# A change to a kernel

A Trainium2 kernel in raw Bass. Each change is traced through the code before it is run; then its result is given, and at the end why.

## The inputs

From the reference program:

~~~python
D_MODEL = 1024
BATCH = 1
SEQ = 256
DEPTH = 1
ATTN_HEAD_DIM = 64
ATTN_HEADS = D_MODEL // ATTN_HEAD_DIM
ATTN_KV_HEADS = ATTN_HEADS // 4
ATTN_GROUP = ATTN_HEADS // ATTN_KV_HEADS
WINDOW = 128
MLSTM_HEADS = 8
MLSTM_V_DIM = D_MODEL // MLSTM_HEADS
MLSTM_QK_DIM = MLSTM_V_DIM // 2
MLSTM_CHUNK = 64
CONV_WIDTH = 4
GATE_SOFTCAP = 15.0
D_FF = ((8 * D_MODEL // 3 + 127) // 128) * 128
FFN_RESIDUAL_WEIGHT = 0.5
NORM_EPS = 1e-6
SZ_AQ = ATTN_HEADS * ATTN_HEAD_DIM
SZ_AK = ATTN_KV_HEADS * ATTN_HEAD_DIM
SZ_AV = ATTN_KV_HEADS * ATTN_HEAD_DIM
SZ_MQ = MLSTM_HEADS * MLSTM_QK_DIM
SZ_MK = MLSTM_HEADS * MLSTM_QK_DIM
SZ_MV = MLSTM_HEADS * MLSTM_V_DIM
SZ_MO = MLSTM_HEADS * MLSTM_V_DIM
SZ_MI = MLSTM_HEADS
SZ_MF = MLSTM_HEADS
SZ_GATES = 2 * D_MODEL
F_OFFSET = SPLIT_POINTS[7]
IN_WIDTH = SPLIT_POINTS[8] + SZ_GATES
MEM_TOKENS = 256
EPS = 1e-6
GLA_HEADS = 4
GLA_DK = 64
GLA_DV = 128
GLA_GATE_RANK = 16
GLA_GATE_NORM = 16.0
GLA_CHUNK = 64
MLA_HEADS = 8
MLA_V = 64
def setup_inputs(seed=0):
    out = dict(first_inputs(seed))
    for name, value in second_inputs(seed + 1).items():
        if name != "x":
            out[name + "_2"] = value
    return out
def setup_inputs(seed=0):
    import zlib
    import numpy as np
    out = dict(_drawn_inputs(seed))
    spreads = {}
    factors = {'attn_sinks': 7.427,
     'mlstm_head_norm': 2.941,
     'norm_mix_2': 3.087,
     'gla_gate_b_2': 2.87,
     'gla_out_norm_2': 7.546,
     'mla_q_a_norm_2': 8.0,
     'mla_kv_a_norm_2': 8.0,
     'mla_q_norm_2': 8.0,
     'mla_k_norm_2': 8.0,
     'norm_xa_2': 8.0,
     'norm_mem_2': 8.0,
     'xa_q_norm_2': 8.0,
     'xa_k_norm_2': 8.0,
     'norm_ffn_2': 13.47,
     'ffn_conv_b_2': 18.749}
    for name, (base, spread) in spreads.items():
        noise = np.random.default_rng([zlib.crc32(name.encode()), seed]).standard_normal(out[name].shape)
        drawn = base * np.exp(spread * noise) if base else spread * noise
        out[name] = __import__('jax').numpy.asarray(drawn.astype(out[name].dtype))
    for name, factor in factors.items():
        out[name] = (out[name] * factor).astype(out[name].dtype)
    return out
~~~

## The kernel

This version passes the check below. Parts that the changes do not touch are left out, as marked.

~~~python
import numpy as np
import concourse.bass as bass
from concourse import mybir
from contextlib import ExitStack
P = 128
T = 256
TB = T // P
D = 1024
DC = D // P
FF = 2816
FC = FF // P
FP = FC // 2
# ... lines 13 to 21 left out
V_FFN1, V_MIX, V_FFN2, V_FINAL, V_MIX2, V_XA, V_MEM, V_FFN3 = 0, 8, 16, 24, 32, 40, 48, 56
# ... lines 23 to 27 left out
V_FIN32 = 248
I_AQ, I_AK, I_AV, I_MQK, I_MV, I_MO, I_MI, I_G = 0, 1024, 1280, 1536, 2560, 3584, 4608, 4624
J_Q, J_K, J_V, J_ALR, J_OG, J_CQ, J_CKV, J_PE = 0, 256, 512, 1024, 1040, 1552, 1808, 1936
STAGES = [("f1u", 22, 22), ("f1d", 8, 4), ("wq", 4, 4), ("wkv", 2, 2), ("wmqk", 4, 4), ("wmv", 4, 4),
# ... lines 32 to 85 left out
def build(nc, A, consts, out):
    f32, f32r, i32 = mybir.dt.float32, mybir.dt.float32r, mybir.dt.int32
    ALU, ACT = mybir.AluOpType, mybir.ActivationFunctionType
    MUL, ADD, SUB, MAX, MIN = ALU.mult, ALU.add, ALU.subtract, ALU.max, ALU.min
    SLAB0, ACC0, SLABS = first_numbers()
    ctx = ExitStack()
    with ctx:
# ... lines 93 to 95 left out
        def S(name):
            name = SHARED.get(name, (name, 0))[0]
            if name not in sems:
                sems[name] = ctx.enter_context(nc.semaphore("s_" + name))
            return sems[name]
        def signal(name, count):
            return S(name), SHARED.get(name, (name, 0))[1] + count
# ... lines 103 to 105 left out
        xT = sb("xT", [P, DC, T])
        ah = sb("ah", [P, DC, T], f32r)
        al = sb("al", [P, DC, T], f32r)
        xn = sb("xn", [P, DC, T])
        sq = sb("sq", [P, 4, 512])
# ... lines 111 to 152 left out
        with ExitStack() as sc:
# ... lines 154 to 176 left out
            with ExitStack() as s2:
                bh = sb("bh", [P, DC, T], f32r, scope=s2)
                bl = sb("bl", [P, DC, T], f32r, scope=s2)
                ch = sb("ch", [P, DC, T], f32r, scope=s2)
                cl = sb("cl", [P, DC, T], f32r, scope=s2)
                mgb = sb("mgb", [P, 512], scope=s2)
                mgs = sb("mgs", [P, 512], scope=s2)
        with ExitStack() as sc:
# ... lines 185 to 218 left out
            with ExitStack() as s1:
                mh = sb("mh", [P, DC, T], f32r, scope=s1)
                ml = sb("ml", [P, DC, T], f32r, scope=s1)
# ... lines 222 to 236 left out
        def col(n, lo=0, hi=P):
            return vec[lo:hi, n:n + 1]
        def pairs(t, j):
            return t[:, 2 * j:2 * j + 2, :].rearrange("p c t -> p (c t)")
        def rpair(t, j):
            return t[:, :, :].rearrange("p c t -> p (c t)")[:, bass.ds(j * 512, 512)]
        def f(ap):
            return ap.bitcast(f32)
# ... lines 245 to 262 left out
        def looped(eng, n, body, peel=False):
            if peel:
                body(0, False)
            if n > 2:
                with eng.Fori(1 if peel else 0, n - 1) as i:
                    body(i, False)
            else:
                for i in range(1 if peel else 0, n - 1):
                    body(i, False)
            body(n - 1, True)
# ... lines 273 to 292 left out
        def split_hi(act, s, i=0):
            if s >= SLABS:
                return
            loaded(act, s, i)
            slot = s % 2
            if s in EXTRA:
                slab_used(act, s - 2)
                todo = parts(EXTRA[s], wh, slot)
                for n, (d, r) in enumerate(todo):
                    ins = nc.scalar.activation(d, r, ACT.Copy)
                ins.then_inc(S("w_hi"), 2)
                return
            nk, nw = shape_of(s)
            for half, (a, b) in enumerate(halves(nk)):
                if s >= 2:
                    slab_used(act, s - 2, i, half if shape_of(s - 2) == (nk, nw) and s - 2 not in EXTRA else 1)
                nc.scalar.activation(wh[:, slot, a * nw:b * nw], raw[:, slot, a * nw:b * nw],
                                     ACT.Copy).then_inc(S("w_hi"), 1)
        def split_lo(dve, s, i=0):
            if s >= SLABS:
                return
            slot = s % 2
            if s in EXTRA:
                dve.wait_ge(*signal("w_hi", 2 * s + 2))
                for (d, r), (h, _) in zip(parts(EXTRA[s], wl, slot), parts(EXTRA[s], wh, slot)):
                    ins = nc.vector.tensor_tensor(d, r, f(h), SUB)
                ins.then_inc(S("w_lo"), 2)
                return
            nk, nw = shape_of(s)
            for half, (a, b) in enumerate(halves(nk)):
                dve.wait_ge(*signal("w_hi", 2 * s + half + 1 + 4 * i))
                nc.vector.tensor_tensor(wl[:, slot, a * nw:b * nw], raw[:, slot, a * nw:b * nw],
                                        f(wh[:, slot, a * nw:b * nw]), SUB).then_inc(S("w_lo"), 1)
        block = ctx.enter_context(nc.Block())
        @block.sync
        def _(sp):
# ... lines 329 to 332 left out
            def load(s, i, src, kind=None):
                if s >= 2:
                    sp.wait_ge(*signal("w_lo", 2 * s - 2 + 4 * i))
                nk, nw = shape_of(s)
# ... lines 337 to 344 left out
                sp.dma_start(d, src).then_inc(S(f"raw{s % 2}"), 16)
            def many(name, w, first):
                s0, count = SLAB0[name], dict((n, c) for n, c, _ in STAGES)[name]
                def body(i):
                    for r in range(2):
                        load(s0 + r, i, w[:, :, bass.ds(first + i * 512 + r * 256, 256)])
# ... lines 351 to 379 left out
            def feed_forward(up, down, gate_w, up_w, down_w):
                g = gate_w.rearrange("(k p) c -> p k c", p=P)
                u = up_w.rearrange("(k p) c -> p k c", p=P)
                s0 = SLAB0[up]
                if s0 == 0:
                    load(0, 0, g[:, :, 0:256])
                    load(1, 0, u[:, :, 0:256])
                    sp.dma_start(cst[:, 256:C_ALL], consts[:, 256:C_ALL]).then_inc(S("consts"), 16)
                    gains_and_biases()
                with sp.Fori(1 if s0 == 0 else 0, FP) as i:
                    for r, w in ((0, g), (1, u)):
                        sp.wait_ge(*signal("w_lo", 2 * (s0 + r) - 2 + 4 * i))
                        d = raw[:, (s0 + r) % 2, 0:2048].rearrange("p (k c) -> p k c", k=8)
                        sp.dma_start(d, w[:, :, bass.ds(i * 256, 256)]).then_inc(S(f"raw{(s0 + r) % 2}"), 16)
                d = down_w.rearrange("(k p) c -> p k c", p=P)
                s0 = SLAB0[down]
                with sp.Fori(0, 4) as i:
                    for r in range(2):
                        load(s0 + r, i, d[:, 11 * r:11 * r + 11, bass.ds(i * 256, 256)])
# ... lines 399 to 434 left out
        def _(pe):
            mm = nc.tensor.matmul
            def normed_input(st):
                return lambda k: k % 2 == 0 and pe.wait_ge(*signal(st + "_lo", k // 2 + 1))
# ... lines 439 to 460 left out
            def open_acc(n, i=0):
                if n >= 2:
                    acc_freed(pe, n - 2, i)
            def product(s, i, nk, n, xh, xl, k0=0, first=True, last=True, tokens=False,
                        before=None):
                o, slot = L[n % 2], s % 2
                for half, (ka, kb) in enumerate(halves(nk)):
                    lo_ready(pe, s, i, half)
                    for k in range(ka, kb):
                        if before is not None:
                            before(k)
                        for m in range(2):
                            dst = o[:, m * T:(m + 1) * T]
                            st = first and k == 0 and m == 0
                            en_ = last and k == nk - 1 and m == 1
                            if tokens:
                                c = slice(k * 256, (k + 1) * 256)
                                t = slice(m * P, (m + 1) * P)
                                xa, xb = xh[:, k0 + k, t], xl[:, k0 + k, t]
                                three = ((xa, wh[:, slot, c]), (xb, wh[:, slot, c]), (xa, wl[:, slot, c]))
                            else:
                                c = slice(k * 256 + m * P, k * 256 + (m + 1) * P)
                                xa, xb = xh[:, k0 + k, :], xl[:, k0 + k, :]
                                three = ((wh[:, slot, c], xa), (wh[:, slot, c], xb), (wl[:, slot, c], xa))
                            for q, (a, b) in enumerate(three):
                                ins = mm(dst, a, b, start=st and q == 0, stop=en_ and q == 2, skip_group_check=True)
                    ins.then_inc(S("w_used"), 1)
            def opening(name, st, xh, xl, extra=None):
                s, n = SLAB0[name], ACC0[name]
                open_acc(n)
                product(s, 0, 8, n, xh, xl, before=normed_input(st))
                norm_sums(st)
                open_acc(n + 1)
                if extra is not None:
# ... lines 495 to 512 stand in the diff
                if then is not None:
                    then()
                with pe.Fori(1, FP) as i:
                    for r in range(2):
                        pe.wait_ge(free_sem(n + r), (n + r - 2) // 2 + 1 + i)
                        product(s + r, i, 8, n + r, ah, al)
                s, n = SLAB0[down], ACC0[down]
                for q in range(4):
                    open_acc(n + q)
                    for r in range(2):
                        if q == 0:
                            pe.wait_ge(*signal(up + "_hl", FP if r else 6))
                        product(s + 2 * q + r, 0, 11, n + q, hh, hl, k0=11 * r, first=r == 0, last=r == 1)
# ... lines 526 to 648 left out
            for m in range(MIX):
# ... lines 650 to 659 left out
                product(s + m, 0, 8, n + m, ah, al, tokens=4 <= m < 8,
                        before=(lambda k: k == 4 and at_transposes(u)) if odd and u < 8 else None)
# ... lines 662 to 678 left out
            def m_numerators(h):
# ... lines 680 to 687 left out
                    den = mm(Q[5][0:8, b * P:T], hot(h), sc_, start=h == 0 and b == 0, stop=h == 7 and b == 1,
                             skip_group_check=True)
# ... lines 690 to 699 stand in the diff
            for h in range(8):
                m_numerators(h)
            attention_projection(1)
            head_sums("m", sq, 8, Q[4], 0, True)
# ... lines 704 to 713 stand in the diff
            def mem_rows(k):
                if k == 4:
# ... lines 716 to 718 left out
            for k in range(2, 8):
                open_acc(n + k)
                product(s + k, 0, 8, n + k, ah, al, tokens=k in (4, 5), before=mem_rows if k == 6 else None)
                if k == 2:
                    pe.wait_ge(*signal("la_sq", 2))
                    mm(Q[3][:, 0:T], ones, sq[:, 2, 0:T], start=True, stop=False, skip_group_check=True)
                    mm(Q[3][:, 0:T], ones, sq[:, 2, T:512], start=False, stop=False, skip_group_check=True)
                    mm(Q[3][:, T:512], ones, sq[:, 3, 0:T], start=False, stop=True, skip_group_check=True).then_inc(S("la_sum"), 1)
# ... lines 727 to 857 left out
            s, n = SLAB0["wo2"], ACC0["wo2"]
            for k in range(4):
                open_acc(n + k)
                product(s + k, 0, 8, n + k, ah, al, before=None if k else lambda c: c % 2 == 0 and
                        pe.wait_ge(*signal("go_lo" if c < 4 else "lo_lo", c // 2 % 2 + 1)))
            opening("xq", "n6", mh, ml)
            head_sums("xx", sq, 8, Q[1], 0, True)
            spread("xf", 0, 8, Q[2:4], lambda j: (pe.wait_ge(*signal("xx_r", 1)),
                                                       j >= 2 and pe.wait_ge(*signal("xf_use", j - 1))))
            pe.wait_ge(*signal("xf_use", 4))
            in_turn(2, *attention("xa", [2, 2],
# ... lines 869 to 876 stand in the diff
                    if b == 0:
                        acc_freed(pe, ACC0["f3d"] + 2 * g)
                        acc_freed(pe, ACC0["f3d"] + 2 * g + 1)
                    for c in range(4):
                        ins = nc.tensor.transpose(Q[2 * b + g][:, c * P:(c + 1) * P],
                                                  xT[:, 4 * g + c, b * P:(b + 1) * P], ident)
                    ins.then_inc(S("res_ps"), 1)
# ... lines 884 to 900 stand in the diff
                    A_(root[:, 0:4], vv[:, 0:4], ACT.Sqrt).then_inc(S(st + "_sd"), 1)
                else:
                    act.wait_ge(*signal(st + "_ss", 1))
                    A_(root[:, 0:2], Q[0][:, T:T + 2], ACT.Sqrt, bias=eps).then_inc(S(st + "_sd"), 1)
            def from_accs(name):
                n = ACC0[name]
                return lambda e, j: acc_freed(e, n + j)
            def stage_loop(name, nslabs, evac, st=None):
                s, n = SLAB0[name], ACC0[name]
                def body(i, last):
                    for r in range(2):
                        if last and r == 1:
# ... lines 913 to 931 stand in the diff
                    else:
                        acc_freed(act, n, i)
                        A_(sil[:, :], sil[:, :], ACT.Silu).then_inc(S(up + "_si"), 1)
                    if last:
                        split_hi(act, s + 2 * i + 3)
                    else:
                        split_hi(act, s + 3, i)
                    acc_freed(act, n + 1, i)
                    A_(rpair(hh, i), hid[:, :], ACT.Copy).then_inc(S(up + "_hh"), 1)
# ... lines 941 to 953 stand in the diff
                        act.wait_ge(*signal(st + "_mx", 4 * u + h + 1))
                        w = units[u] * P
                        A_(prob[:, u % 2, h, 0:w], prob[:, u % 2, h, 0:w], ACT.Exp, bias=rmx[:, u % 2, h:h + 1],
                           scale=-1.0, accum_out=rsm[:, u % 2, h:h + 1]).then_inc(S(st + "_ex"), 1)
# ... lines 958 to 982 left out
            def small(dst, src):
                act.dma_start(dst, src).then_inc(S("small_in"), 16)
# ... lines 985 to 994 left out
            def sines():
# ... lines 996 to 1003 stand in the diff
                name, v, dst, k = ("wmo", V_BMO, sigo, m - 8) if m < 12 else ("wg", V_BG, gate, m - 12)
                acc_freed(act, ACC0[name] + k)
                for half in range(2):
                    c = 2 * k + half
                    ins = A_(dst[:, c, :], stmp[:, k % 2, half * T:(half + 1) * T], ACT.Sigmoid, bias=col(v + c))
                ins.then_inc(S("sig"), 1)
            exps, transposed = attention("at", [1, 2] * 4, prob1, probT1, sinks=True)
            s_mix = SLAB0["wmqk"]
            for m in range(MIX):
                u, odd = divmod(m, 2)
                split_hi(act, s_mix + m + 1)
# ... lines 1015 to 1020 left out
                if m == 1:
# ... lines 1022 to 1024 left out
                    A_(ti[:, T:512], Q[4][0:8, T:512], ACT.Tanh, bias=bif[:, 3:4], scale=1.0 / 15).then_inc(S("if_use"), 1)
                    act.wait_ge(*signal("if_use", 1))
                    A_(lse[:, :], ti[:, T:512], ACT.Exp, scale=-15.0).then_inc(S("m_e"), 1)
                    act.wait_ge(*signal("m_e", 1))
                    A_(lse[:, :], lse[:, :], ACT.Ln, bias=1.0).then_inc(S("m_e"), 1)
                elif m == 17:
                    act.wait_ge(*signal("conv", 32))
# ... lines 1032 to 1037 left out
            def m_weights(j):
                act.wait_ge(*signal("m_D", 4 * j + 4))
                v = wm[:, 2 * j:2 * j + 2, :]
                A_(v, v, ACT.Exp, scale=-1.0).then_inc(S("m_w"), 1)
# ... lines 1042 to 1044 left out
            for j in range(4):
                act.wait_ge(*signal("at_yo", 2 * j + 2))
                A_(pairs(ah, j), pairs(aq, j), ACT.Copy).then_inc(S("at_hi"), 1)
# ... lines 1048 to 1053 left out
            for j in range(4):
                act.wait_ge(*signal("m_nu", j + 1))
                A_(sq[:, j, :], pairs(xn, j), ACT.Square).then_inc(S("m_hs"), 1)
            split_hi(act, s + 3)
            act.wait_ge(*signal("m_v", 1))
            A_(gm[:, :], gm[:, :], ACT.Sqrt, bias=eps[0:8, :]).then_inc(S("m_sd"), 1)
            split_hi(act, s + 4)
            for j in range(4):
                act.wait_ge(*signal("mo_y", j + 1))
                A_(pairs(bh, j), pairs(xn, j), ACT.Copy).then_inc(S("mo_hi"), 1)
            s = SLAB0["pm"]
            for k in range(4):
# ... lines 1066 to 1079 stand in the diff
                    A_(sq[:, 2, :], pairs(cq, 0), ACT.Square).then_inc(S("la_sq"), 1)
                    acc_freed(act, n + 1)
                    A_(sq[:, 3, 0:T], ckv[:, :], ACT.Square).then_inc(S("la_sq"), 1)
                    A_(kr[64:96, 1, :], kpe[64:96, :], ACT.Square).then_inc(S("kpe_sq"), 1)
                elif k == 3:
                    act.wait_ge(*signal("la_sum", 1))
                    A_(sq[:, 0, 0:T], Q[3][:, 0:T], ACT.Sqrt, bias=eps, scale=1.0 / 256)
                    A_(sq[:, 0, T:512], Q[3][:, T:512], ACT.Sqrt, bias=eps, scale=1.0 / P).then_inc(S("la_sd"), 1)
                elif k == 4:
                    act.wait_ge(*signal("la_n", 3))
                    A_(cqh[:, 0:2, :], cq[:, :, :], ACT.Copy).then_inc(S("la_hi"), 1)
                    A_(cqh[:, 2, :], ckv[:, :], ACT.Copy).then_inc(S("la_hi"), 1)
                elif k == 5:
# ... lines 1093 to 1095 left out
                    A_(lg[:, :], lg[:, :], ACT.Exp, scale=-1.0).then_inc(S("gl_l"), 1)
                    act.wait_ge(*signal("gl_l", 2))
                    A_(lg[:, :], lg[:, :], ACT.Ln, bias=1.0).then_inc(S("gl_l"), 1)
                elif k == 6:
# ... lines 1100 to 1102 left out
                    A_(lg[:, :], cum[:, :], ACT.Exp, scale=1.0 / 16).then_inc(S("gl_e"), 1)
                    act.wait_ge(*signal("gl_e", 1))
                    act.wait_ge(*signal("gl_d", 1))
                    A_(cum[:, :], cum[:, :], ACT.Exp, scale=-1.0 / 16).then_inc(S("gl_e"), 1)
                    A_(zg[:, :], zg[:, :], ACT.Exp, scale=-1.0 / 16).then_inc(S("gl_e"), 1)
                elif k == 7:
                    acc_freed(act, n + 6)
                    A_(pairs(sog, 0), stmp[:, 0, :], ACT.Silu).then_inc(S("sog"), 1)
            slab_used(act, s + 7)
            split_hi(act, SLAB0["xk0"])
            for j in range(4):
# ... lines 1114 to 1117 left out
                A_(sq[:, j, :], Q[2 + j][:, :], ACT.Square, scale=1.0 / 32).then_inc(S("n7_sq"), 1)
            acc_freed(act, n + 7)
            A_(pairs(sog, 1), stmp[:, 1, :], ACT.Silu).then_inc(S("sog"), 1)
# ... lines 1121 to 1128 left out
            A_(ketok[:, :, :].rearrange("p b c -> p (b c)"), Q[1][:, :], ACT.Copy).then_inc(S("gl_ketok"), 1)
            for j in range(4):
                acc_freed(act, ACC0["ukv"] + j)
                A_(xn[0:64, 2 * j:2 * j + 2, :], kh[0:64, 2 * j:2 * j + 2, :], ACT.Square).then_inc(S("mk_hs"), 1)
            norm_root("n7")
            act.wait_ge(*signal("mk_ss", 1))
            A_(r8[:, :], Q[4][0:8, :], ACT.Sqrt, bias=eps[0:8, :], scale=1.0 / 96).then_inc(S("ml_sd"), 1)
            split_hi(act, SLAB0["xv"])
            split_hi(act, SLAB0["xv"] + 1)
            for j in range(2):
                act.wait_ge(*signal("gl_or", 1))
                A_(sq[:, j, :], pairs(xn, j), ACT.Square).then_inc(S("gl_hs"), 1)
            act.wait_ge(*signal("gl_ss", 1))
            A_(gs8[:, 0:T], Q[3][0:8, 0:T], ACT.Sqrt, bias=eps[0:8, :], scale=1.0 / P).then_inc(S("gl_sd"), 1)
# ... lines 1143 to 1146 left out
            split_hi(act, s)
            exps(1)
            split_hi(act, s + 1)
            transposed(1)
            exps(2)
            for j in range(2):
                act.wait_ge(*signal("go_y", j + 1))
                A_(pairs(ah, j), pairs(xn, j), ACT.Copy).then_inc(S("go_hi"), 1)
            transposed(2)
            exps(3)
            transposed(3)
# ... lines 1158 to 1166 stand in the diff
            for j in range(4):
                if j < 2:
                    acc_freed(act, ACC0["xq"] + j)
                A_(sq[:, j, :], pairs(xq, j), ACT.Square).then_inc(S("xx_hs"), 1)
            act.wait_ge(*signal("xx_ss", 1))
            A_(sx8[:, 0:T], Q[1][0:8, 0:T], ACT.Sqrt, bias=eps[0:8, :], scale=1.0 / P).then_inc(S("xx_sd"), 1)
            in_turn(2, *attention("xa", [2, 2], prob3, probT3))
# ... lines 1174 to 1181 stand in the diff
                A_(res[:, k, 0:512], Q[2 * k][:, :], ACT.Copy).then_inc(S("resa"), 1)
        @block.vector
        def _(dve):
# ... lines 1185 to 1189 left out
                dve.wait_ge(*signal("dve_step", steps[0]))
            def row_parts(r, sig, o0=0):
# ... lines 1192 to 1203 stand in the diff
                    n = 4
                    dve.wait_ge(*signal("n5_ss", 1))
                    link(V.tensor_scalar(vv[:, 2:4], Q[0][:, T:T + 2], EPS, None, ADD))
                    V.scalar_tensor_tensor(vv[:, 0:2], vv[:, 2:4], EPS, Q[0][:, T + 2:T + 4], MUL, ADD).then_inc(S("n5_v"), 1)
                dve.wait_ge(*signal(st + "_sd", 1))
                V.reciprocal(rcol[:, 0:n], root[:, 0:n]).then_inc(S(st + "_rc"), 1)
                dve.wait_ge(*signal(st + "_rc", 1))
                dve.wait_ge(*signal(st + "_sp", 1))
                if st == "n5":
                    V.tensor_copy(std[:, 0:T], Q[1][:, 0:T])
                V.tensor_copy(rstd[:, 0:T], Q[0][:, 0:T]).then_inc(S(st + "_rs"), 1)
                dve.wait_ge(*signal(st + "_rs", 1))
            def lows(st, src, xh, xl, n, j0=0):
                for j in range(n):
                    dve.wait_ge(*signal(st + "_hi", j + 1))
                    V.tensor_tensor(pairs(xl, j0 + j), pairs(src, j0 + j), f(pairs(xh, j0 + j)), SUB)\
                        .then_inc(S(st + "_lo"), 1)
            def stage_loop(name, nslabs, evac, st=None):
                s, n = SLAB0[name], ACC0[name]
                def body(i, last):
                    for r in range(2):
                        if last and r == 1:
                            split_lo(dve, s + 2 * i + 2)
                        else:
                            split_lo(dve, s + r + 1, i)
                        if st is not None and isinstance(i, int) and i + r == 0:
# ... lines 1230 to 1238 stand in the diff
                    if conv:
                        for j in range(3):
                            for m in range(2):
# ... lines 1242 to 1247 left out
                                else:
                                    dve.wait_ge(*signal(up + "_cv", 6 * i + 2 * j + m - 1))
                                    ins = V.scalar_tensor_tensor(o, x, w, o, MUL, ADD)
# ... lines 1251 to 1257 stand in the diff
                    V.tensor_tensor(hid[:, :], L[(n + 1) % 2][:, :], sil[:, :], MUL).then_inc(free_sem(n + 1), 1)
                    if last:
                        split_lo(dve, s + 2 * i + 3)
                    else:
                        split_lo(dve, s + 3, i)
                    dve.wait_ge(*signal(up + "_hh", i + 1))
                    V.tensor_tensor(rpair(hl, i), hid[:, :], f(rpair(hh, i)), SUB).then_inc(S(up + "_hl"), 1)
# ... lines 1265 to 1272 stand in the diff
                        split_lo(dve, s + 2 * q + 1)
                    split_lo(dve, s + 2 * q + 2)
# ... lines 1275 to 1280 stand in the diff
                    V.tensor_tensor(rpair(xT, i * 2 + r), L[(n + r) % 2][:, :], rpair(xT, i * 2 + r), ADD)\
                        .then_inc(free_sem(n + r), 1)
                return evac
            def attention(st, units, prob, scale, mask, yout, sink=None):
# ... lines 1285 to 1325 left out
            for j in range(4):
                dve.wait_ge(*signal("x_ps", j + 1))
                V.tensor_copy(pairs(xT, j), Q[j][:, :]).then_inc(S("x_ok"), 1)
# ... lines 1329 to 1332 left out
            def narrow_inputs():
# ... lines 1334 to 1353 left out
                link(V.tensor_scalar(turn[R, :], turn[R, :], MAGIC, None, SUB))
# ... lines 1355 to 1357 left out
                link(V.tensor_scalar(tmpr[R, :], quarter[R, :], float(np.pi), TWO_PI, ALU.is_gt, MUL))
                link(V.tensor_tensor(quarter[R, :], quarter[R, :], tmpr[R, :], SUB))
# ... lines 1360 to 1367 stand in the diff
            def with_bias(name, dst, v):
                def evac(i, r):
                    k = 2 * i + r
                    scaled_out(name, k, dst(k))
                    acc_freed(dve, ACC0[name] + k)
                    for m in range(2):
                        ins = V.tensor_scalar(dst(k)[:, m, :], dst(k)[:, m, :], col(v + 2 * k + m), None, ADD)
                    ins.then_inc(S("biased"), 1)
# ... lines 1376 to 1383 stand in the diff
            s, n = SLAB0["wkv"], ACC0["wkv"]
            split_lo(dve, s + 1)
            scaled_out("wkv", 0, two_t(stmp[:, 0, :]))
            acc_freed(dve, n)
            for c in range(2):
                for e in range(2):
                    for to in range(2):
                        ins = V.tensor_scalar(akd[64 * to:64 * to + 64, 2 * c + e, :],
                                              stmp[64 * e:64 * e + 64, 0, c * T:(c + 1) * T],
                                              col(V_BK + c, 64 * e, 64 * e + 64), None, ADD)
# ... lines 1394 to 1421 left out
            def conv(c):
                part = std[:, (c % 2) * T:(c % 2 + 1) * T]
                for j in range(4):
# ... lines 1425 to 1427 left out
                    else:
                        dve.wait_ge(*signal("conv", 4 * c + j))
                        ins = V.scalar_tensor_tensor(pad[:, c, 3:T + 3] if j == 3 else part, x, w, part, MUL, ADD)
                    ins.then_inc(S("conv"), 1)
            def m_gates():
# ... lines 1433 to 1439 left out
                V.tensor_tensor(gm[:, :], Gc[:, :], Mx[:, :], SUB).then_inc(S("m_gm"), 1)
            def m_exponents(heads):
                for h in heads:
                    dve.wait_ge(*signal("mm_sp", h // 2 + 1))
                    for b in range(TB):
                        a = acol[:, b, h:h + 1]
                        V.tensor_scalar(wm[:, h, b * 256:b * 256 + T - b * P], Q[h // 2][:, (h % 2) * T + b * P:(h % 2) * T + T],
                                        a, a, MAX, SUB).then_inc(S("m_D"), 1)
# ... lines 1448 to 1489 left out
            def attention_out(k):
                slab_used(dve, SLAB0["pa"] + k)
                V.tensor_tensor(pairs(gate, k), L[(ACC0["pa"] + k) % 2][:, :], pairs(gate, k), MUL)\
                    .then_inc(free_sem(ACC0["pa"] + k), 1)
# ... lines 1494 to 1501 left out
            for j in range(4):
                dve.wait_ge(*signal("m_num", 2 * j + 2))
                V.tensor_copy(pairs(xn, j), Q[j][:, :]).then_inc(S("m_nu"), 1)
# ... lines 1505 to 1526 left out
            split_lo(dve, SLAB0["pm"])
            lows("mo", xn, bh, bl, 4)
            attention_out(3)
            acc_freed(dve, ACC0["pa"] + 2)
            acc_freed(dve, ACC0["pa"] + 3)
            for k in range(4):
                s, n = SLAB0["pm"] + k, ACC0["pm"] + k
                split_lo(dve, s + 1)
                slab_used(dve, s)
                V.tensor_tensor(mgb[:, :], L[n % 2][:, :], pairs(gate, 4 + k), MUL).then_inc(free_sem(n), 1)
                acc_freed(dve, n)
# ... lines 1538 to 1553 stand in the diff
                    V.tensor_tensor(alr, Q[2][0:16, 0:T], rstd[0:16, 0:T], MUL).then_inc(S("alr"), 1)
                elif k == 4:
                    dve.wait_ge(*signal("la_sd", 1))
                    link(V.reciprocal(sq[:, 1, :], sq[:, 0, :]))
                    for c in range(2):
                        V.scalar_tensor_tensor(cq[:, c, :], cq[:, c, :], col(V_QA + c), sq[:, 1, 0:T], MUL, MUL).then_inc(S("la_n"), 1)
                    V.scalar_tensor_tensor(ckv[:, :], ckv[:, :], col(V_KVA), sq[:, 1, T:512], MUL, MUL).then_inc(S("la_n"), 1)
                elif k == 5:
                    dve.wait_ge(*signal("gl_z", 1))
                    for c in range(2):
                        ins = V.tensor_scalar(zg[:, c * T:(c + 1) * T], Q[1][:, c * T:(c + 1) * T], col(V_GATEB + c), None, ADD)
                    ins.then_inc(S("gl_zr"), 1)
                    dve.wait_ge(*signal("la_hi", 2))
                    V.tensor_tensor(cql[:, 0:2, :], cq[:, :, :], f(cqh[:, 0:2, :]), SUB).then_inc(S("la_lo"), 2)
                    V.tensor_tensor(cql[:, 2, :], ckv[:, :], f(cqh[:, 2, :]), SUB).then_inc(S("la_lo"), 1)
# ... lines 1569 to 1604 left out
            def query_out(j):
# ... lines 1606 to 1610 left out
                V.tensor_copy(pairs(qh, j), L[(n_ + j) % 2][:, :]).then_inc(free_sem(n_ + j), 1)
# ... lines 1612 to 1633 left out
            V.tensor_copy(pairs(xq, 2), L[ACC0["xk0"] % 2][:, :]).then_inc(free_sem(ACC0["xk0"]), 1)
# ... lines 1635 to 1685 left out
            for part, t, g, banks in (("mqf", qh, col(V_MLAQ), Q[1:3]), ("mkf", kh, gk1[0:96, :], (Q[4], Q[0]))):
                if part == "mkf":
                    dve.wait_ge(*signal("k_fill", 1))
                for j in range(4):
                    dve.wait_ge(*signal(part + "_sp", j + 1))
                    rows = P if part == "mqf" else 96
                    V.scalar_tensor_tensor(t[0:rows, 2 * j:2 * j + 2, :], t[0:rows, 2 * j:2 * j + 2, :], g,
                                           two_t(banks[j % 2][0:rows, :]), MUL, MUL).then_inc(S(part + "_use"), 1)
# ... lines 1694 to 1732 left out
            for j in range(2):
                dve.wait_ge(*signal("gf_sp", j + 1))
                link(V.tensor_tensor(pairs(xn, j), (Q[5], Q[4])[j][:, :], pairs(xn, j), MUL))
                V.scalar_tensor_tensor(pairs(xn, j), pairs(xn, j), col(V_GLA), pairs(sog, j), MUL, MUL).then_inc(S("go_y"), 1)
# ... lines 1737 to 1746 left out
            lows("go", xn, ah, al, 2)
# ... lines 1748 to 1751 left out
            lows("lo", xn, ah, al, 2, j0=2)
            final_normed(range(4, 8))
            dve.wait_ge(*signal("final", 2))
            s, n = SLAB0["wo2"], ACC0["wo2"]
            for k in range(4):
# ... lines 1757 to 1763 stand in the diff
            row_parts(rx8[:, 0:T], "xx_r")
            acc_freed(dve, ACC0["xq"])
            acc_freed(dve, ACC0["xq"] + 1)
            for j in range(4):
                dve.wait_ge(*signal("xf_sp", j + 1))
                V.scalar_tensor_tensor(pairs(xq, j), pairs(xq, j), col(V_XQ if j < 2 else V_XK), Q[2 + j % 2][:, :], MUL, MUL)\
                    .then_inc(S("xf_use"), 1)
            def y_third(u, bank):
                return V.tensor_copy(xn[:, 0:4, u * P:(u + 1) * P], bank[:, :].rearrange("p (c q) -> p c q", c=4))
# ... lines 1773 to 1780 stand in the diff
                dve.wait_ge(*signal("res_ps", 2 * k + 2))
                V.tensor_copy(res[:, k, 512:1024], Q[2 * k + 1][:, :]).then_inc(S("resd"), 1)
        @block.gpsimd
        def _(pool):
            G = nc.gpsimd
            def norm_pairs(st):
                for j in range(1, 4):
                    pool.wait_ge(*signal(st + "_sq", j + 1))
                    if j > 1:
                        pool.wait_ge(*signal(st + "_ps", j - 1))
                    G.tensor_tensor(sq[:, 0, :], sq[:, 0, :], sq[:, j, :], ADD).then_inc(S(st + "_ps"), 1)
                    if st == "n5":
                        if j > 1:
                            pool.wait_ge(*signal("n5_ps2", j - 1))
                        G.tensor_tensor(pairs(xn, 0), pairs(xn, 0), pairs(xn, j), ADD).then_inc(S("n5_ps2"), 1)
            def feed_forward(up):
                with pool.Fori(0, FP) as i:
                    pool.wait_ge(*signal(up + "_si", i + 1))
                    G.tensor_tensor(two_t(sil[:, :]), two_t(sil[:, :]), factor, MUL).then_inc(S(up + "_sr"), 1)
# ... lines 1800 to 1803 left out
            pool.wait_ge(*signal("sines", 1))
# ... lines 1805 to 1846 left out
~~~

## The check

Each version is built for the chip and then run in the instruction-level simulator with its race detector on. The run must end, and the outputs must be finite and agree with the reference within bounds. A version can fail by a data race, a semaphore race, a deadlock, NaN or inf, wrong values, a read of memory that it has not written, or a refusal by the build. The simulator fills memory that was never written with NaN and refuses most reads of bytes that still belong to an earlier tile.

## Change 1, to the kernel above

~~~diff
--- before.py
+++ after.py
@@ -495,18 +495,11 @@
                     product(s + 1, 0, 8, n + 1, xh, xl, before=lambda k: (late(st)(k), extra(k)))
                 else:
                     product(s + 1, 0, 8, n + 1, xh, xl, before=late(st))
-            def two(name, xh, xl, nk=8, tokens=False, count=None):
+            def by_pairs(name, st, xh, xl, nk=8):
                 s, n = SLAB0[name], ACC0[name]
-                count = count or dict((a, b) for a, b, _ in STAGES)[name]
-                def body(i):
-                    for r in range(2):
-                        open_acc(n + r, i)
-                        product(s + r, i, nk, n + r, xh, xl, tokens=tokens)
-                if count > 2:
-                    with pe.Fori(0, count // 2) as i:
-                        body(i)
-                else:
-                    body(0)
+                for k in range(4):
+                    open_acc(n + k)
+                    product(s + k, 0, nk, n + k, xh, xl, before=normed_input(st) if k == 0 else None)
             def feed_forward(up, down, st, then=None):
                 s, n = SLAB0[up], ACC0[up]
                 opening(up, st, ah, al)
@@ -690,10 +683,9 @@
                 den.then_inc(S("m_num"), 1)
             def attention_projection(k):
                 open_acc(ACC0["pa"] + k)
-                product(SLAB0["pa"] + k, 0, 8, ACC0["pa"] + k, ah, al)
+                product(SLAB0["pa"] + k, 0, 8, ACC0["pa"] + k, ah, al, before=normed_input("at") if k == 0 else None)
             for h in range(4):
                 m_scores(h)
-            pe.wait_ge(*signal("at_lo", 4))
             attention_projection(0)
             for h in range(4, 8):
                 m_scores(h)
@@ -704,10 +696,8 @@
             attention_projection(2)
             spread("mf", 0, 8, Q[0:4], lambda j: pe.wait_ge(*signal("m_r", 1)))
             attention_projection(3)
-            pe.wait_ge(*signal("mo_lo", 4))
-            two("pm", bh, bl)
-            pe.wait_ge(*signal("mg_lo", 4))
-            two("wo", ch, cl)
+            by_pairs("pm", "mo", bh, bl)
+            by_pairs("wo", "mg", ch, cl)
             feed_forward("f2u", "f2d", "n3")
             opening("w2", "n5", ah, al)
             s, n = SLAB0["w2"], ACC0["w2"]
@@ -869,8 +859,7 @@
                       lambda u, h: (xq[:, h, u * P:(u + 1) * P], xq[:, 4 + h, :]),
                       prob3, probT3, lambda u, b, h: xv[:, b, h * P:(h + 1) * P],
                       [(0, P, h * P, [h]) for h in range(4)]))
-            pe.wait_ge(*signal("xo_lo", 2))
-            two("xo", mh, ml, nk=4)
+            by_pairs("xo", "xo", mh, ml, nk=4)
             feed_forward("f3u", "f3d", "n8")
             for b in range(TB):
                 for g in range(2):
@@ -884,17 +873,25 @@
         @block.scalar
         def _(act):
             A_ = nc.scalar.activation
-            def norm_parts(st, g, ready, src=xT, xh=ah):
+            def norm_part(st, g, ready, j, src=xT, xh=ah):
+                ready(act, j)
+                for c in (2 * j, 2 * j + 1):
+                    ins = A_(xh[:, c, :], src[:, c, :], ACT.Copy, scale=col(g + c))
+                ins.then_inc(S(st + "_hi"), 1)
+                ins = A_(sq[:, j, :], pairs(src, j), ACT.Square, scale=1.0 / 32)
+                if st == "n5":
+                    for c in (2 * j, 2 * j + 1):
+                        ins = A_(xn[:, c, :], src[:, c, :], ACT.Square, scale=col(V_FIN32 + c))
+                ins.then_inc(S(st + "_sq"), 1)
+            def norm_parts(st, g, ready):
                 for j in range(4):
-                    ready(act, j)
-                    for c in (2 * j, 2 * j + 1):
-                        ins = A_(xh[:, c, :], src[:, c, :], ACT.Copy, scale=col(g + c))
-                    ins.then_inc(S(st + "_hi"), 1)
-                    ins = A_(sq[:, j, :], pairs(src, j), ACT.Square, scale=1.0 / 32)
-                    if st == "n5":
-                        for c in (2 * j, 2 * j + 1):
-                            ins = A_(xn[:, c, :], src[:, c, :], ACT.Square, scale=col(V_FIN32 + c))
-                    ins.then_inc(S(st + "_sq"), 1)
+                    norm_part(st, g, ready, j)
+            def updating(name, part):
+                for k in range(4):
+                    split_hi(act, SLAB0[name] + k + 1)
+                    if k >= 1:
+                        part(k - 1)
+                part(3)
             def norm_root(st):
                 if st == "n5":
                     act.wait_ge(*signal("n5_v", 1))
@@ -913,19 +910,21 @@
                             split_hi(act, s + 2 * i + 2)
                         else:
                             split_hi(act, s + r + 1, i)
-                        if st is not None and isinstance(i, int) and i + r == 0:
+                        if st is not None and isinstance(i, int) and i + r == 1:
                             norm_root(st)
                         if evac is not None:
                             slab_used(act, s + r, i)
                             evac(i, r)
                 looped(act, nslabs // 2, body, peel=st is not None and nslabs > 2)
-            def feed_forward(up, down, st, conv=False, then=None):
+            def feed_forward(up, down, st, conv=False, then=None, part=None):
                 s, n = SLAB0[up], ACC0[up]
                 def body(i, last):
                     if last:
                         split_hi(act, s + 2 * i + 2)
                     else:
                         split_hi(act, s + 2, i)
+                    if isinstance(i, int) and i == 0:
+                        norm_root(st)
                     if conv:
                         act.wait_ge(*signal(up + "_cv", 6 * i + 6))
                         A_(sil[:, :], gcv[:, :], ACT.Silu).then_inc(S(up + "_si"), 1)
@@ -941,13 +940,16 @@
                     if then is not None and isinstance(i, int) and i == 0:
                         then()
                 split_hi(act, s + 1)
-                norm_root(st)
-                looped(act, FP, body, peel=then is not None)
+                looped(act, FP, body, peel=True)
                 s = SLAB0[down]
                 for q in range(4):
                     if q > 0:
                         split_hi(act, s + 2 * q + 1)
+                        if part is not None:
+                            part(q - 1)
                     split_hi(act, s + 2 * q + 2)
+                if part is not None:
+                    part(3)
             def attention(st, units, prob, probT, sinks=False):
                 def exps(u):
                     for h in range(4):
@@ -996,8 +998,8 @@
                 act.wait_ge(*signal("angles", 1))
                 A_(rope_c[64:P, :], rope_c[64:P, :], ACT.Sin)
                 A_(rope_s[64:P, :], rope_s[64:P, :], ACT.Sin).then_inc(S("sines"), 1)
-            feed_forward("f1u", "f1d", "n1", then=sines)
-            norm_parts("n2", V_MIX, from_accs("f1d"))
+            feed_forward("f1u", "f1d", "n1", then=sines,
+                         part=lambda j: norm_part("n2", V_MIX, from_accs("f1d"), j))
             stage_loop("wq", 4, None, st="n2")
             stage_loop("wkv", 2, None)
             def sigmoid(m):
@@ -1066,14 +1068,12 @@
                 split_hi(act, s + k + 1)
                 act.wait_ge(*signal("mg", k + 1))
                 A_(pairs(ch, k), mgs[:, :], ACT.Copy).then_inc(S("mg_hi"), 1)
-            stage_loop("wo", 4, None)
-            norm_parts("n3", V_FFN2, from_accs("wo"))
-            feed_forward("f2u", "f2d", "n3")
-            norm_parts("n5", V_MIX2, from_accs("f2d"))
+            updating("wo", lambda j: norm_part("n3", V_FFN2, from_accs("wo"), j))
+            feed_forward("f2u", "f2d", "n3", part=lambda j: norm_part("n5", V_MIX2, from_accs("f2d"), j))
             s, n = SLAB0["w2"], ACC0["w2"]
             for k in range(8):
                 split_hi(act, s + k + 1)
-                if k == 0:
+                if k == 1:
                     norm_root("n5")
                 elif k == 2:
                     acc_freed(act, n)
@@ -1158,9 +1158,12 @@
             for j in range(2):
                 act.wait_ge(*signal("ml_yo", 2 * j + 2))
                 A_(pairs(ah, 2 + j), pairs(xn, 2 + j), ACT.Copy).then_inc(S("lo_hi"), 1)
+            def xa_part(j):
+                norm_part("n6", V_XA, from_accs("wo2"), j, xh=mh)
             for k in range(1, 4):
                 split_hi(act, s + k + 1)
-            norm_parts("n6", V_XA, from_accs("wo2"), xh=mh)
+                xa_part(k - 1)
+            xa_part(3)
             stage_loop("xq", 2, None, st="n6")
             act.wait_ge(*signal("xk_ok", 1))
             acc_freed(act, ACC0["xk1"])
@@ -1174,8 +1177,7 @@
             for j in range(2):
                 act.wait_ge(*signal("xa_yo", 2))
                 A_(pairs(mh, j), pairs(xn, j), ACT.Copy).then_inc(S("xo_hi"), 1)
-            stage_loop("xo", 4, None)
-            norm_parts("n8", V_FFN3, from_accs("xo"))
+            updating("xo", lambda j: norm_part("n8", V_FFN3, from_accs("xo"), j))
             feed_forward("f3u", "f3d", "n8", conv=True)
             for k in range(2):
                 act.wait_ge(*signal("res_ps", 2 * k + 1))
@@ -1192,12 +1194,21 @@
                 n = r.shape[1]
                 link(V.tensor_copy(rh[:, o0:o0 + n], r))
                 V.tensor_tensor(rl[:, o0:o0 + n], r, f(rh[:, o0:o0 + n]), SUB).then_inc(S(sig), 1)
-            def norm_lows(st, g, src=xT, xh=ah, xl=al):
+            def norm_low(st, g, j, src=xT, xh=ah, xl=al):
+                dve.wait_ge(*signal(st + "_hi", j + 1))
+                for c in (2 * j, 2 * j + 1):
+                    ins = V.scalar_tensor_tensor(xl[:, c, :], src[:, c, :], col(g + c), f(xh[:, c, :]), MUL, SUB)
+                ins.then_inc(S(st + "_lo"), 1)
+            def norm_lows(st, g):
                 for j in range(4):
-                    dve.wait_ge(*signal(st + "_hi", j + 1))
-                    for c in (2 * j, 2 * j + 1):
-                        ins = V.scalar_tensor_tensor(xl[:, c, :], src[:, c, :], col(g + c), f(xh[:, c, :]), MUL, SUB)
-                    ins.then_inc(S(st + "_lo"), 1)
+                    norm_low(st, g, j)
+            def updating(name, evac, low):
+                for k in range(4):
+                    split_lo(dve, SLAB0[name] + k + 1)
+                    evac(k // 2, k % 2)
+                    if k >= 1:
+                        low(k - 1)
+                low(3)
             def norm_factor(st):
                 n = 2
                 if st == "n5":
@@ -1230,9 +1241,12 @@
                             norm_factor(st)
                         evac(i, r)
                 looped(dve, nslabs // 2, body, peel=st is not None and nslabs > 2)
-            def feed_forward(up, down, st, conv=False, then=None):
+            def feed_forward(up, down, st, conv=False, then=None, low=None):
                 s, n = SLAB0[up], ACC0[up]
                 def body(i, last):
+                    if isinstance(i, int) and i == 0:
+                        split_lo(dve, s + 2)
+                        norm_factor(st)
                     slab_used(dve, s, i)
                     gdst = gpad[:, :, 2:T + 2] if conv else two_t(sil[:, :])
                     V.tensor_tensor(gdst, two_t(L[n % 2][:, :]), factor, MUL).then_inc(free_sem(n), 1)
@@ -1251,7 +1265,7 @@
                                 ins.then_inc(S(up + "_cv"), 1)
                     if last:
                         split_lo(dve, s + 2 * i + 2)
-                    else:
+                    elif not isinstance(i, int) or i > 0:
                         split_lo(dve, s + 2, i)
                     slab_used(dve, s + 1, i)
                     dve.wait_ge(*signal(up + "_sr", i + 1))
@@ -1265,8 +1279,7 @@
                     if then is not None and isinstance(i, int) and i == 0:
                         then()
                 split_lo(dve, s + 1)
-                norm_factor(st)
-                looped(dve, FP, body, peel=then is not None)
+                looped(dve, FP, body, peel=True)
                 s, n = SLAB0[down], ACC0[down]
                 for q in range(4):
                     if q > 0:
@@ -1275,6 +1288,10 @@
                     slab_used(dve, s + 2 * q + 1)
                     V.scalar_tensor_tensor(pairs(xT, q), L[(n + q) % 2][:, :], 1.0 if conv else 0.5, pairs(xT, q),
                                            MUL, ADD).then_inc(free_sem(n + q), 1)
+                    if low is not None and q > 0:
+                        low(q - 1)
+                if low is not None:
+                    low(3)
             def add_to_x(name, s, n):
                 def evac(i, r):
                     slab_used(dve, s + r, i)
@@ -1360,8 +1377,7 @@
                 BOUND = 3.1415925
                 V.tensor_scalar(rope_c[R, :], quarter[R, :], BOUND, -BOUND, MIN, MAX)
                 V.tensor_scalar(rope_s[R, :], ang[R, :], BOUND, -BOUND, MIN, MAX).then_inc(S("angles"), 1)
-            feed_forward("f1u", "f1d", "n1", then=narrow_inputs)
-            norm_lows("n2", V_MIX)
+            feed_forward("f1u", "f1d", "n1", then=narrow_inputs, low=lambda j: norm_low("n2", V_MIX, j))
             def scaled_out(name, k, dst):
                 slab_used(dve, SLAB0[name] + k)
                 V.tensor_tensor(dst, two_t(L[(ACC0[name] + k) % 2][:, :]), factor, MUL).then_inc(free_sem(ACC0[name] + k), 1)
@@ -1376,8 +1392,10 @@
                 return evac
             def straight(name, nslabs, evac, st=None):
                 for k in range(nslabs):
-                    split_lo(dve, SLAB0[name] + k + 1)
+                    if st is None or k != 1:
+                        split_lo(dve, SLAB0[name] + k + 1)
                     if k == 0 and st is not None:
+                        split_lo(dve, SLAB0[name] + 2)
                         norm_factor(st)
                     evac(k // 2, k % 2)
             straight("wq", 4, with_bias("wq", lambda k: aq[:, 2 * k:2 * k + 2, :], V_BQ), st="n2")
@@ -1538,16 +1556,16 @@
                 V.tensor_tensor(mgs[:, :], mgb[:, :], pairs(gate, k), ADD).then_inc(S("mg"), 1)
                 dve.wait_ge(*signal("mg_hi", k + 1))
                 V.tensor_tensor(pairs(cl, k), mgs[:, :], f(pairs(ch, k)), SUB).then_inc(S("mg_lo"), 1)
-            stage_loop("wo", 4, add_to_x("wo", SLAB0["wo"], ACC0["wo"]))
-            norm_lows("n3", V_FFN2)
-            feed_forward("f2u", "f2d", "n3")
-            norm_lows("n5", V_MIX2)
+            updating("wo", add_to_x("wo", SLAB0["wo"], ACC0["wo"]), lambda j: norm_low("n3", V_FFN2, j))
+            feed_forward("f2u", "f2d", "n3", low=lambda j: norm_low("n5", V_MIX2, j))
             s, n = SLAB0["w2"], ACC0["w2"]
             def acc(k):
                 return L[(n + k) % 2]
             for k in range(8):
-                split_lo(dve, s + k + 1)
+                if k != 1:
+                    split_lo(dve, s + k + 1)
                 if k == 0:
+                    split_lo(dve, s + 2)
                     norm_factor("n5")
                 elif k == 3:
                     dve.wait_ge(*signal("alr_ps", 1))
@@ -1757,7 +1775,9 @@
                 if k > 0:
                     split_lo(dve, s + k + 1)
                 add_to_x("wo2", s, n)(k // 2, k % 2)
-            norm_lows("n6", V_XA, xh=mh, xl=ml)
+                if k > 0:
+                    norm_low("n6", V_XA, k - 1, xh=mh, xl=ml)
+            norm_low("n6", V_XA, 3, xh=mh, xl=ml)
             straight("xq", 2, lambda i, r: scaled_out("xq", r, xq[:, 2 * r:2 * r + 2, :]), st="n6")
             dve.wait_ge(*signal("xx_sd", 1))
             link(V.reciprocal(rx8[:, 0:T], sx8[:, 0:T]))
@@ -1773,8 +1793,7 @@
             in_turn(2, *attention("xa", [2, 2], prob3, 128 ** -0.5, lambda b: cst[:, C_ZERO:C_ZERO + 256], y_third))
             dve.wait_ge(*signal("xa_yo", 2))
             lows("xo", xn, mh, ml, 2)
-            stage_loop("xo", 4, add_to_x("xo", SLAB0["xo"], ACC0["xo"]))
-            norm_lows("n8", V_FFN3)
+            updating("xo", add_to_x("xo", SLAB0["xo"], ACC0["xo"]), lambda j: norm_low("n8", V_FFN3, j))
             dve.wait_ge(*signal("gpad0", 1))
             feed_forward("f3u", "f3d", "n8", conv=True)
             for k in range(2):
~~~

### Trace

1. Hunks in order.
- PE: `two` becomes `by_pairs`, with `before=normed_input(st)` on slab 0. It serves pm (mo_lo), wo (mg_lo) and xo (xo_lo, nk=4). `attention_projection(0)` takes at_lo per chunk pair.
- ACT: `norm_part` is split per pair (xh, sq, and xn for n5), with `updating` around it. `norm_root` moves behind the split of slab s+2 in `stage_loop`, `feed_forward` and w2. `peel=True` is now fixed. Norm parts run inside f1d, f2d, wo, wo2 and xo.
- DVE: `norm_low` and `updating` are added. `split_lo(s+2)` moves ahead of `norm_factor` in `feed_forward`, `straight` and w2, and the later duplicate is skipped.

2. `by_pairs` waits. `normed_input` waits for `k // 2 + 1` at even k. With nk=8 the values are 1, 2, 3, 4; with nk=4 they are 1, 2. `lows("mo", xn, bh, bl, 4)` gives four, the pm loop gives `mg_lo` four times, and `lows("xo", xn, mh, ml, 2)` gives two. Chunk pair j is read only after its own low, and each low follows its high. Slabs 1 to 3 follow slab 0 on PE, so they need no wait. `open_acc(n + k)` with i=0 names the same accumulators as the former (n + r, i).

3. Does the pipelined norm overwrite operands that PE still reads? n2, n3, n5 and n8 write ah/al while PE reads hh/hl, ch/cl, hh/hl and mh/ml respectively. n6 writes mh/ml while wo2 reads ah/al. Part 0 first waits for `acc_freed` of the stage's accumulator 0, which follows a finished product of that stage. The Trainium skill's TensorE page says matmuls complete in program order, so older readers of the destination are done. xT pair j is updated by DVE at evac j, and ACT reads it only after that accumulator is freed.

4. Deadlock in `updating("wo")`. ACT: split_hi(s+1); split_hi(s+2), part 0; split_hi(s+3), part 1; split_hi(s+4), part 2; part 3. DVE: split_lo(s+1), evac 0; split_lo(s+2), evac 1, low 0; split_lo(s+3), evac 2, low 1; then split_lo(s+4), evac 3, low 2, low 3. Part 0 needs evac 0, which needs only slab s. Low 0 needs part 0, which needs nothing after evac 0. Each middle trip repeats this one slab later, so no cycle appears. xo has the same form.

5. Down projections. At q=1 ACT splits s+3, then part 0 waits for evac 0. DVE reaches evac 0 after split_lo(s+2), whose high ACT wrote at q=0. DVE low 0 comes after evac 1, which needs split_hi(s+4); ACT issues that right after part 0. At q=3 ACT does split_hi(s+7), part 2, split_hi(s+8), part 3; DVE evac 3 needs split_lo(s+8), which precedes part 3. This ends without a cycle. wo2 has the `updating` order with ml and mh.

6. Feed-forward start. ACT: split_hi(s+1), split_hi(s+2), norm_root. DVE: split_lo(s+1), split_lo(s+2), norm_factor. split_hi(s+2) needs PE to finish slab s, and that product runs before `norm_sums(st)`. Slab s+1 is already split, so its `late` hook can receive the root. The load of s+2 waits `2 * (s0 + r) - 2 + 4 * i` = 2·s0+2 at r=0, i=1, which slab s's lows give. In the first body DVE skips the second split (`elif not isinstance(i, int) or i > 0`). Trips 1 to 9 are the Fori; trip 10 is `last` and takes the first branch. Each slab is split once.

7. `straight` and w2. For wq, k=0 splits s+1 and s+2, k=1 splits none, k=2 splits s+3, k=3 splits s+4. xq gets s+1 and s+2. w2 skips k=1 likewise; on ACT, norm_root("n5") waits for n5_v, which DVE issues at k=0 after split_lo(s+2). These counts agree.

8. ACT `stage_loop`: is `i + r == 1` met once? For xq, looped has n=1, so only (0, 1) meets it. For wq, nslabs // 2 = 2 and peel is true, so `body(0, False)` and `body(1, True)` both pass integers. (0, 1) meets the test and (1, 0) meets it too. `norm_root("n2")` therefore runs twice, the second time after split_hi(s+3). The former test `== 0` was met once.

9. What does the second call do? It waits for n2_ss ≥ 1, already true, reads `Q[0][:, T:T + 2]`, rewrites root[:, 0:2] and raises n2_sd again. split_hi(s+3) waits for all of slab s+1, whose product includes the `late` hook. `norm_factor` needs rc before sp, so if that hook issues the n2 spread, PE waited for rc and DVE had finished reading root. The hook's body is left out. The data is still the old sum if nothing rewrote those columns, so the root would be identical.

10. Is that read in conflict on bank Q[0]? DVE's `V.tensor_copy(rstd[:, 0:T], Q[0][:, 0:T])` follows sp. No printed edge puts it before the second ACT read: loaded(s+3) goes back only to slab s+1's lows, which precede norm_factor. The Trainium skill's PSUM page counts two simultaneous reads from different engines as a collision. In time they should lie apart: after the spread the rest of slab s+1 runs, and the ACT splits of s+3 (1024 columns per half) come before the Sqrt. Two reads do not alter bytes. Later PE slabs from s+4 need ACT's split_hi(s+4), issued after the Sqrt on an in-order queue; any Q[0] writer before that is in left-out lines.

11. Does the extra increment spoil a later wait? `S` and `signal` map names through SHARED, whose table is left out. If n2_sd has its own semaphore, its only printed wait is for 1, and that wait precedes the second increment through rc and PE. If it shares one with a later norm, that norm's wait could pass early. The printed lines do not show which.

12. Operands. norm_part and norm_low hold the old instructions unchanged in shape; sq pairs are still summed by `norm_pairs` in order j. No new buffer is allocated.

13. Weighing. No deadlock, unwritten read or wrong count follows from the new pipelines. The one definite slip is the doubled `norm_root("n2")`, which recomputes the same value. It turns into a failure only if n2_sd is shared or if the unordered same-bank reads are flagged. The riskiest new access is that second read of Q[0] with its root write; `slab_used(act, s - 2, ...)` inside split_hi(s+3) orders it after PE's slab s+1. A pass is forecast, with substantial doubt.

Verdict before the run: it passes the check (chance of passing: 57 in 100).

### Result

The version failed with a data race.

~~~text
PsumBankConflict: PSUM bank conflict (core 0): Activation READ(part0) and the earlier DVE READ(part0) both use PSUM bank 2, partitions 0-31, and nothing orders them: the earlier instruction is DVE instruction #149 and engine Activation is only synchronized with DVE instructions through #148.
Prior Instruction I-8024 : DVE TensorCopy wait:S[s_norm_sp]>=2 out=[dt.float32@rstd_set:[[512, 128], [1, 256]]] in=[dt.float32@part0_set:[[512, 128], [1, 256]]]  update:S[s_norm_rs]++1
Current Instruction I-6845 : ACT Activation wait:S[s_norm_ss]>=2 out=[dt.float32@root_set:[[4, 128], [1, 2]]] in=[dt.float32@part0_set+256:[[512, 128], [1, 2]], dt.float32@cst_set+1346:[[1347, 128], [1, 1]], 1, 0] func=ActivationFunctionType.Sqrt  update:S[s_norm_sd]++1
~~~

## Trying a fix

Steps 8 to 10 already found this. Activation's Sqrt waiting for `s_norm_ss` >= 2 is the second `norm_root("n2")`; the DVE copy #149 waiting for `s_norm_sp` >= 2 is `norm_factor`'s `rstd` copy. Activation is synchronized only through #148. The repair must call the root once, at (0, 1).

~~~diff
--- before.py
+++ after.py
@@ -911,5 +911,5 @@
                         else:
                             split_hi(act, s + r + 1, i)
-                        if st is not None and isinstance(i, int) and i + r == 1:
+                        if st is not None and isinstance(i, int) and i == 0 and r == 1:
                             norm_root(st)
                         if evac is not None:
~~~

For wq only (0, 1) now meets the test, so the late read of Q[0] and the extra increment of `s_norm_sd` both vanish. For xq, `body(0, True)` still meets it at r == 1. The other root calls are guarded by i == 0 or k == 1. The remaining risk is a hidden fault in the early norm parts or the newly peeled f3u, where left-out lines take part; the traced waits there agree. Chance of passing: 83 in 100.

The patched version passed the check.

The run confirms that one root call for `wq` removes the reported conflict, and no second fault showed in the simulator; the patched version was not run on a chip. The patch cures the fault and gives up no part of the change. Whether the surplus increment alone would have failed stays untested. The forecast's "The other root calls are guarded by i == 0 or k == 1" is false: `norm_root("n7")` stands bare and runs once.

## Why change 1 failed

The rule is from the message and the Trainium skill's PSUM page: two engines reading one PSUM bank and partitions must be ordered, since a read against a read collides too. Before the change the test `i + r == 0` was met only by (0, 0), and DVE waits for the `_sd` increment of that single root before its copy. The new test is met again at (1, 0), and no wait puts that second Sqrt after the copy.

On a chip, overlapping reads raise PSUM_COLLISION and return wrong data, so harm is possible whenever they overlap.

The trace in hindsight. Step 8 found the doubled call, and step 10 found the exact pair and wrote that no printed edge orders it. Step 10 then went wrong: "In time they should lie apart" and "Two reads do not alter bytes". Estimated distance was taken for an order, although a race detector asks for a synchronizing edge. The second sentence, taken as a sign of no harm, also goes against the PSUM page, which measured a ScalarE read against a VectorE read as a collision with wrong data for the readers. The missing edge alone gave the verdict.

Step 13 made failure depend on the reads being "flagged", which the check's race detector made certain enough to forecast.

Step 11 left sharing open, which was fair with the table unprinted. The message's names and thresholds now show that norms share `s_norm_sd`, so the surplus increment could have let a later norm's wait pass early; no run tested that alone. The patched version lacks both.

To carry over. When a one-time call in a peeled loop is moved to another trip, enumerate every (i, r) that meets the new condition. Where an instruction reads or writes a PSUM bank that another engine also reads or writes in the same 32-partition quadrant, require an order by semaphores, direct or through other waits, not a time estimate.
